# A change to a kernel

A Trainium2 kernel in Tile for eight cores. Each change is traced through the code before it is run; then its result is given, and at the end why.

## The inputs

From the reference program:

~~~python
D_MODEL = 2048
BATCH = 1
SEQ = 256
DEPTH = 1
D_MIX = D_MODEL
A_WIDTH = D_MIX // 2
A_HEADS = 8
A_HEAD_DIM = A_WIDTH // A_HEADS
IDX_HEADS = 16
IDX_DIM = 64
TOPK_MAX = 256
Q_BLOCK = 64
B_WIDTH = D_MIX - A_WIDTH
B_HEADS = 4
B_KEY_WIDTH = B_WIDTH // 2
B_DK = B_KEY_WIDTH // B_HEADS
B_DV = B_WIDTH // B_HEADS
GATE_RANK = 16
GATE_TEMP = 16.0
CHUNK = 64
NUM_BUCKETS = 32
MAX_DISTANCE = 128
EPS = 1e-6
IN_WIDTHS = (A_WIDTH, A_WIDTH, A_WIDTH, A_WIDTH,
             IDX_HEADS * IDX_DIM, IDX_DIM, IDX_HEADS,
             B_KEY_WIDTH, B_KEY_WIDTH, B_WIDTH, B_WIDTH,
             GATE_RANK)
IN_COLS = sum(IN_WIDTHS)
kernel_name = "hymba_dsa_gla_adaln_trunk"
_drawn_inputs = setup_float32
def setup_float32(seed: int = 0) -> dict:
    key = jax.random.key(0)
    ks = jax.random.split(key, 12)
    f32 = jnp.float32
    nrm = lambda k, shape, s: jax.random.normal(k, shape, f32) * s
    return {
        "x": nrm(ks[0], (BATCH, SEQ, D_MODEL), 1.0),
        "c": nrm(ks[1], (BATCH, D_MODEL), 1.0),
        "w_ada": nrm(ks[2], (DEPTH, D_MODEL, 3 * D_MODEL), 0.5 * D_MODEL ** -0.5),
        "b_ada": nrm(ks[3], (DEPTH, 3 * D_MODEL), 0.02),
        "norm_g": 1.0 + nrm(ks[4], (DEPTH, D_MODEL), 0.02),
        "w_in": nrm(ks[5], (DEPTH, D_MODEL, IN_COLS), D_MODEL ** -0.5),
        "w_alpha_up": nrm(ks[6], (DEPTH, GATE_RANK, B_KEY_WIDTH), GATE_RANK ** -0.5),
        "b_alpha": nrm(ks[7], (DEPTH, B_KEY_WIDTH), 0.02),
        "gla_g": 1.0 + nrm(ks[8], (DEPTH, B_DV), 0.02),
        "w_out": nrm(ks[9], (DEPTH, D_MIX, D_MODEL), D_MIX ** -0.5),
        "rel_bias": nrm(ks[10], (NUM_BUCKETS, A_HEADS), 0.5),
        "final_g": 1.0 + nrm(ks[11], (D_MODEL,), 0.02),
    }
def setup_float32(seed=0):
    import zlib
    import numpy as np
    out = dict(_drawn_inputs(seed))
    spreads = {}
    factors = {'b_ada': 3.811,
     'norm_g': 7.565,
     'b_alpha': 30.617,
     'gla_g': 33.376,
     'rel_bias': 3.618,
     'final_g': 8.644}
    for name, (base, spread) in spreads.items():
        noise = np.random.default_rng([zlib.crc32(name.encode()), seed]).standard_normal(out[name].shape)
        drawn = base * np.exp(spread * noise) if base else spread * noise
        out[name] = __import__('jax').numpy.asarray(drawn.astype(out[name].dtype))
    for name, factor in factors.items():
        out[name] = (out[name] * factor).astype(out[name].dtype)
    return out
def setup_inputs():
    return {k: jnp.asarray(v).astype(jnp.bfloat16) for k, v in setup_float32(0).items()}
~~~

## The kernel

This version passes the check below. Lines that stand in the diff are not repeated here, as marked.

~~~python
import math
import numpy as np
from concourse import bass, mybir
from concourse import libnrt as L
BF = mybir.dt.bfloat16
F32 = mybir.dt.float32
SYNC = mybir.DependencyInfo(mybir.DependencyClass.Sync, mybir.DependencyReason.DATA)
ACT = mybir.ActivationFunctionType
OP = mybir.AluOpType
AX = mybir.AxisListType
GROUPS = [list(range(8))]
EIGHT = ("core_a", "core_b", "hbm")
NEG = -(2.0 ** 100)
TAKEN = -(2.0 ** 127)
CLAMP = 16.0 * 80.0
def input_shard_spec():
    return {
        "w_alpha_up": (None, None, ("core_a", "core_b")),
        "b_alpha": (None, ("core_a", "core_b")),
        "gla_g": (None, "hbm"),
        "w_out": (None, None, EIGHT),
        "rel_bias": (None, EIGHT),
        "final_g": (EIGHT,),
    }
def bucket_bounds():
    d = np.arange(256)
    df = np.maximum(d, 1).astype(np.float32)
    large = 16 + (np.log(df / np.float32(16)) / np.float32(math.log(8.0)) * np.float32(16)).astype(np.int32)
    large = np.minimum(large, 31)
    return np.where(d < 16, d, large)
def onehot_table():
    b = bucket_bounds()
    t = np.zeros((33, 384), np.float32)
    for j in range(383):
        d = 255 - j
        if d >= 0:
            t[b[d], j] = 1.0
        else:
            t[32, j] = 1.0
    return t
def selection_table():
    t = np.zeros((128, 32), np.float32)
    for p in range(128):
        t[p, p % 32] = 1.0
    return t
def head_table():
    t = np.zeros((16, 16), np.float32)
# ... lines 48 to 57 stand in the diff
    return t
def peer(arm, r):
    phys = L.logical_to_physical_core_id(arm.logical - arm.logical % 8 + r, arm.node_id_4)
    pa = L.PhysicalAddress.from_phys(phys, node_id=arm.node_id_4)
    return dict(pid=pa.pnc, routing_id=pa.rid, dma_engine_mask=L.get_dma_mask_from_physical(arm.pa.phys, phys))
def arrivals(arm, r):
    phys = L.logical_to_physical_core_id(arm.logical - arm.logical % 8 + r, arm.node_id_4)
    return L.get_dma_mask_from_physical(phys, arm.pa.phys).bit_count()
def kernel(tc, ins, outs):
    nc = tc.nc
    with (
        tc.sbuf_pool(name="sb", bufs=1) as sb,
        tc.tile_pool(name="ps", bufs=8, space=bass.MemoryType.PSUM) as ps,
        tc.tile_pool(name="dr", bufs=1, space=bass.MemoryType.DRAM) as dr,
    ):
        body(tc, nc, ins, outs[0], sb, ps, dr)
def body(tc, nc, ins, out, sb, ps, dr):
    pid = nc.sync.partition_id()
    pid_pe = nc.tensor.partition_id()
    pid_ve = nc.vector.partition_id()
    par = pid % 2
    pair = pid // 2
    PE, DVE, ACTE, POOL, SP = (nc.tensor, nc.vector, nc.scalar, nc.gpsimd, nc.sync)
# ... lines 81 to 86 stand in the diff
        return ps.tile([128, 512], F32, name=name, tag="b")
    def bank16(name):
        return ps.tile([128, 1024], BF, name=name, tag="b")
    def tile(name, shape, dt=F32):
        return sb.tile(shape, dt, name=name)
    modc = tile("modc", [128, 4])
    modall = tile("modall", [128, 8, 4])
    zst = tile("zst", [128, 8, 2, 2, 16])
    zq = tile("zq", [128, 4, 64])
    zbst = tile("zbst", [128, 2, 256])
    zrx = tile("zrx", [128, 2, 256])
    wsl = tile("wsl", [128, 2, 112], BF)
    ws = tile("ws", [128, 8, 224], BF)
    xst = tile("xst", [128, 2, 256])
    qk = tile("qk", [128, 2, 256])
    vst = tile("vst", [128, 2, 256], BF)
    vv = tile("vv", [128, 2, 2, 128], BF)
    yst = tile("yst", [128, 2, 256], BF)
    gg = tile("gg", [128, 2, 256], BF)
    msk = tile("msk", [32, 256], BF)
    mall = tile("mall", [128, 2, 256], BF)
    ssrow = tile("ssrow", [1, 256])
    ssall = tile("ssall", [2, 256])
    mixb = tile("mixb", [128, 256], BF)
    mixball = tile("mixball", [128, 8, 256], BF)
    mixa = tile("mixa", [128, 2, 128], BF)
    mixaall = [tile(f"mixaall{t}", [128, 8, 128], BF) for t in range(2)]
    zall = [tile(f"zall{t}", [128, 8, 256], BF) for t in range(2)]
    zssall = [tile(f"zssall{t}", [128, 8]) for t in range(2)]
    shared = [t[:] for t in (modall, ws, zq, zrx, qk, vv, gg, mall, ssall, mixball, *mixaall, *zall, *zssall)]
    E = mybir.EngineType
    with (
        tc.manual_schedule(engines={E.PE, E.DVE, E.Activation, E.Pool, E.SP}),
        tc.collective(replica_groups=GROUPS, shared_outs=shared, sems=15) as cc,
    ):
        (S_WS, S_MOD, S_Z, S_ZB, S_X, S_V, S_Y, S_M, S_SS, S_MB, S_MA0, S_MA1, S_O0, S_O1, LOC) = cc.sems
        sent = {r: 0 for r in range(8)}
        LINC = POOL.remote_dma_broadcast_local_sem_inc
        def bcast(dst, src, sem, **pat):
            for r in range(8):
                sent[r] += LINC
            return cc.remote_dma_broadcast_einops(dst, src, remote_sem=sem, local_sem=LOC, **pat)
        def exchange(sem, bufs, sends):
            for arm in tc.SwitchCoreId([E.Pool], n=128):
                me = arm.logical % 8
                n = 0
                for r, dst, src in sends(me):
                    to = peer(arm, r)
                    cc.remote_dma(dst, src, remote_sem=sem, local_sem=LOC, **to)
                    n += to["dma_engine_mask"].bit_count()
                if arm.logical < 8:
                    sent[me] += n
                total = sum(arrivals(arm, s) for s in range(8) for r, _, _ in sends(s) if r == me)
                if total:
                    cc.wait_inc(sem, total, acquire=bufs)
        flow = []
        def paced(inst, depth=3):
            if len(flow) >= depth:
                tc.add_manual_dep(inst.ins, flow[-depth], SYNC, reason="bounded number of loads in flight")
            flow.append(inst.ins.name)
        x_sb = tile("x_sb", [128, 2, 2048], BF)
        x_v = ins["x"][0].rearrange("(t p) d -> p t d", p=128)
        ACTE.dma_start(out=x_sb[:, 0, :], in_=x_v[:, 0, :])
        ACTE.dma_start(out=x_sb[:, 1, :], in_=x_v[:, 1, :])
        ACTE.preload_act_table_set("natural_log_exp_and_others")
        crow = tile("crow", [16, 128], BF)
# ... lines 153 to 160 stand in the diff
        onehot = tile("onehot", [33, 384], BF)
        relb = tile("relb", [32, 1], BF)
        for kk in range(0, 16, 4):
            for j in range(2):
                paced(SP.dma_start(out=wss[:, kk:kk + 4, j, :],
                                   in_=w_ada[:, kk:kk + 4, bass.ds(pid * 256 + 2048 * j, 256)]), 5)
            if kk == 0:
                SP.dma_start(out=brow[:], in_=ins["b_ada"].rearrange("o (j c) -> o j c", j=3)[:, :, bass.ds(pid * 256, 256)])
                SP.dma_start(out=gcol[:], in_=ins["norm_g"][0].rearrange("(k p) -> p k", p=128)[:, bass.ds(pid * 2, 2)])
            if kk == 4:
                SP.dma_start(out=relb[:], in_=ins["rel_bias"][:, :])
                SP.dma_start(out=onehot[:], in_=onehot_d[:, :])
        ones = tile("ones", [128, 128], BF)
        DVE.memset(ones[:], 1.0)
        ones32 = tile("ones32", [128, 128])
        DVE.memset(ones32[:], 1.0)
        meanw = tile("meanw", [2, 128])
        DVE.memset(meanw[:], 1.0 / 256.0)
        eps = tile("eps", [128, 1])
        DVE.memset(eps[:], 1e-6)
        qbias = tile("qbias", [128, 1])
        DVE.memset(qbias[:], -0.5 * math.log(128.0))
        DVE.memset(wsl[:, :, 80:96], 0.0)
# ... lines 184 to 195 stand in the diff
            POOL.memset(zssall[t][:], 0.0)
# ... lines 197 to 208 stand in the diff
        DVE.tensor_scalar(csig[:], csig[:], 1.0, None, OP.add)
        DVE.reciprocal(csig[:], csig[:])
        cact_r = tile("cact_r", [16, 128], BF)
        DVE.tensor_tensor(cact_r[:], csig[:], crow[:], OP.mult)
        sq = tile("sq", [128, 2048], BF)
        ssx = tile("ssx", [128, 2])
        rsx = tile("rsx", [128, 2])
        rdg = tile("rdg", [128, 2, 128])
        rbc = tile("rbc", [128, 2, 128])
        uT = tile("uT", [128, 16, 256])
        cT = tile("cT", [128, 16], BF)
        pts = {}
        prb = [None, None]
        def transposes(t):
            for h in range(2):
                pt = pts[t, h] = bank16(f"pxt{t}{h}")
                for k in range(8):
                    kk = 8 * h + k
                    PE.transpose(pt[:, 128 * k:128 * (k + 1)], x_sb[:, t, 128 * kk:128 * (kk + 1)], ident[:])
        def rstd(t):
            ACTE.activation(sq[:], x_sb[:, t, :], ACT.Square, accum_out=ssx[:, t:t + 1])
            ACTE.activation(rsx[:, t:t + 1], ssx[:, t:t + 1], ACT.Ln, scale=1.0 / 2048, bias=eps[:, 0:1])
            ACTE.activation(rsx[:, t:t + 1], rsx[:, t:t + 1], ACT.Exp, scale=-0.5)
        def spread(t):
            DVE.tensor_scalar(rdg[:, t, :], ident32[:], rsx[:, t:t + 1], None, OP.mult)
            prb[t] = bank(f"prb{t}")
            PE.matmul(prb[t][:, 0:128], lhsT=ones32[:], rhs=rdg[:, t, :], start=True, stop=True)
        def spread_copy(t):
            DVE.tensor_copy(out=rbc[:, t, :], in_=prb[t][:, 0:128])
        def scaled(t, h):
            DVE.tensor_tensor(uT[:, 8 * h:8 * h + 8, 128 * t:128 * (t + 1)],
                              pts[t, h][:].rearrange("p (k c) -> p k c", k=8),
                              rbc[:, t, :].unsqueeze(1).to_broadcast([128, 8, 128]), OP.mult)
        transposes(0)
        rstd(0)
        rstd(1)
        pcg = bank16("pcg")
        PE.transpose(pcg[:, 0:16], cact_r[:], ident[0:16, 0:16])
        DVE.tensor_copy(out=cT[:], in_=pcg[:, 0:16])
        spread(0)
        transposes(1)
        spread_copy(0)
        scaled(0, 0)
        spread(1)
        scaled(0, 1)
        spread_copy(1)
        scaled(1, 0)
        scaled(1, 1)
        POOL.tensor_copy(out=relw[0:32, :], in_=relb[:].to_broadcast([32, 128]))
        pmod = bank("pmod")
        warm = bank("warm")
        for k in range(16):
            for j in range(2):
                for h in range(2):
                    c = 2 * j + h
                    PE.matmul(pmod[:, c:c + 1], lhsT=wss[:, k, j, 128 * h:128 * (h + 1)], rhs=cT[:, k:k + 1],
                              start=(k == 0 and c == 0), stop=(k == 15 and c == 3))
            if k == 0:
                for j in range(2):
# ... lines 268 to 280 stand in the diff
        gates = {"mod": made}
        def after(inst, gate):
            tc.add_manual_dep(inst.ins, gates[gate].ins.name, SYNC, reason="leave the queues to the exchange")
        held = SP.dma_start(out=wz[:, 8:12, :], in_=w_in[:, 8:12, bass.ds(wz_off, 256)])
        after(held, "mod")
        paced(held)
        load(wz, w_in, wz_off, (12,))
        wv_off = pair * 256 + par * 4176 + 2048
        load(wv, w_in, wv_off)
        bd = dr.tile([128, 384], BF, name="bd")
        hsel = tile("hsel", [16, 16])
        SP.dma_start(out=hsel[:], in_=head_d[:, :])
        sel = tile("sel", [128, 32])
        SP.dma_start(out=sel[:], in_=sel_d[:, :])
# ... lines 295 to 300 stand in the diff
        SP.dma_start(out=glag[:], in_=ins["gla_g"].rearrange("o p -> p o"))
        xscale = tile("xscale", [128, 1])
        SP.dma_start(out=xscale[:], in_=scale_d[bass.ds(par, 1), :].rearrange("o p -> p o"))
        walpha = tile("walpha", [16, 128], BF)
        SP.dma_start(out=walpha[:], in_=ins["w_alpha_up"][0])
        hT = tile("hT", [128, 16, 256], BF)
        for k in range(16):
            a1 = modall[:, k // 2, k % 2:k % 2 + 1]
            b1 = modall[:, k // 2, 2 + k % 2:3 + k % 2]
            if k in (1, 6, 10, 13):
                POOL.tensor_scalar(hT[:, k, :], uT[:, k, :], a1, b1, OP.mult, OP.add)
            elif k in (2, 5, 8, 12, 15):
                ACTE.activation(hT[:, k, :], uT[:, k, :], ACT.Identity, bias=b1, scale=a1)
            else:
                DVE.tensor_scalar(hT[:, k, :], uT[:, k, :], a1, b1, OP.mult, OP.add)
        def columns(ps_of, w, js, ks):
            for k in ks:
                for j in js:
                    p, first, last = ps_of(j)
                    PE.matmul(p, lhsT=w[:, k, 128 * j:128 * (j + 1)], rhs=hT[:, k, :],
                              start=(k == 0 and first), stop=(k == 15 and last))
        pz = [bank("pz0"), bank("pz1")]
        columns(lambda j: (pz[j][:, 0:256], True, True), wz, (0, 1), range(16))
        def by_rank(a):
            return a.rearrange("p (t r q) -> p r t q", t=2, r=8)
        ACTE.copy(out=zst[:, :, 0], in_=by_rank(pz[0][:, 0:256]))
        gates["z"] = DVE.tensor_copy(out=zst[:, :, 1], in_=by_rank(pz[1][:, 0:256]))
        ACTE.copy(out=zbst[:, 0], in_=pz[0][:, 0:256])
        DVE.tensor_copy(out=zbst[:, 1], in_=pz[1][:, 0:256])
        def zq_sends(me):
            p, i = me // 2, me % 2
            return [(r, zq[:, p, :], zst[:, r].rearrange("p a b c -> p (a b c)")) for r in range(8)] if i == 0 else []
        def zb_sends(me):
            p, i = me // 2, me % 2
            return [(2 * (2 * (p % 2) + j) + e, zrx[:, p // 2], zbst[:, j])
                    for j in range(2) for e in range(2)] if i == 1 else []
        exchange(S_Z, [zq[:]], zq_sends)
        exchange(S_ZB, [zrx[:]], zb_sends)
        wx_off = pair * 256 + par * 1024
# ... lines 340 to 353 stand in the diff
        for k in (8, 12, 0, 4):
            paced(SP.dma_start(out=wo[:, k:k + 4, :], in_=wo_v[:, k:k + 4, :]))
        psm = bank("psm")
        for k in range(16):
            PE.matmul(psm[0:112, 0:256], lhsT=ws[:, k // 2, 112 * (k % 2):112 * (k % 2 + 1)], rhs=hT[:, k, :],
                      start=(k == 0), stop=(k == 15))
# ... lines 360 to 368 stand in the diff
            for k in ks:
# ... lines 370 to 409 stand in the diff
        for i in range(8):
# ... lines 411 to 442 stand in the diff
        POOL.tensor_tensor(qt[:], eq[:], zrx[:, 0], OP.mult)
        px = [bank("px0"), bank("px1")]
        columns(lambda j: (px[j][:, 0:256], True, True), wx, (0, 1), range(16))
        for j in range(2):
            ACTE.activation(xst[:, j, :], px[j][:, 0:256], ACT.Copy, scale=xscale[:, 0:1])
        def x_sends(me):
            p, i = me // 2, me % 2
            return [(2 * p + j, qk[:, i, :], xst[:, j, :]) for j in range(2)]
        exchange(S_X, [qk[:]], x_sends)
        pkt = bank16("pkt")
        for t in range(2):
            PE.transpose(pkt[:, 128 * t:128 * (t + 1)], kt[:, 128 * t:128 * (t + 1)], ident[:])
        pat = bank("pat")
        for t in range(2):
            s = slice(128 * t, 128 * (t + 1))
            PE.matmul(pat[:, s], lhsT=kt[:, s], rhs=qt[:, s], start=True, stop=True)
        ktT = tile("ktT", [128, 2, 128], BF)
        atf = tile("atf", [128, 2, 128], BF)
        ACTE.copy(out=ktT[:], in_=pkt[:, 0:256].rearrange("p (a b) -> p a b", a=2))
        ACTE.copy(out=atf[:], in_=pat[:, 0:256].rearrange("p (a b) -> p a b", a=2))
        atm = tile("atm", [128, 2, 128], BF)
        for t in range(2):
            POOL.affine_select(out=atm[:, t, :], in_=atf[:, t, :], pattern=[[1, 128]], compare_op=OP.is_ge, fill=0.0,
                               base=0, channel_multiplier=-1)
        POOL.memset(atm[0:64, :, 64:128], 0.0)
        inc = sum(bcast(mall[:, t, :], msk[16 * t:16 * (t + 1), :], S_M, repeat="R q s -> S (R q) s") for t in range(2))
        cc.wait_inc(S_M, inc, acquire=[mall[:]])
        py = [bank("py0"), bank("py1")]
        sge = tile("sge", [128, 2, 256])
        ycp = tile("ycp", [128, 2, 256])
        def silu(j):
            ACTE.activation(sge[:, j, :], py[j][:, 0:256], ACT.Exp, scale=-1.0)
            ACTE.activation(sge[:, j, :], sge[:, j, :], ACT.Ln, bias=1.0)
            ACTE.activation(sge[:, j, :], sge[:, j, :], ACT.Exp, scale=-1.0)
            ACTE.copy(out=ycp[:, j, :], in_=py[j][:, 0:256])
            POOL.tensor_tensor(yst[:, j, :], sge[:, j, :], ycp[:, j, :], OP.mult)
        y_of = lambda j: (py[j][:, 0:256], True, True)
        columns(y_of, wy, (0,), range(0, 4))
        pu = [bank("pu0"), bank("pu1")]
        uw = tile("uw", [128, 3, 128])
        for j in range(3):
            lo = 64 * (j % 2)
# ... lines 485 to 499 stand in the diff
            PE.matmul(po[:, s], lhsT=vv[:, 1, t, :], rhs=atm[:, t, :], start=(t == 0), stop=False)
        for j in (1, 2, 3):
            s = slice(64 * j, 64 * (j + 1))
            PE.matmul(po[:, s], lhsT=stm[:, j - 1, :], rhs=qt[:, s], start=False, stop=(j == 3))
        osq = tile("osq", [128, 256], BF)
        osb = tile("osb", [128, 256])
# ... lines 506 to 518 stand in the diff
        dg = tile("dg", [128, 2, 128], BF)
        pT = tile("pT", [128, 384], BF)
        lsl = [slice(0, 128), slice(128, 384)]
        plg = [bank("plg0"), bank("plg1")]
        for t in range(2):
            n = 128 * (t + 1)
# ... lines 525 to 542 stand in the diff
                PE.matmul(pgt[:, h:h + 1], lhsT=wg[:, k, 128 * h:128 * (h + 1)], rhs=cT[:, k:k + 1],
                          start=(k == 0 and h == 0), stop=False)
# ... lines 545 to 550 stand in the diff
        for t in range(2):
            DVE.reciprocal(sm[:, t:t + 1], sm[:, t:t + 1])
# ... lines 553 to 558 stand in the diff
            n = 128 * (t + 1)
            for b in range(t + 1):
                PE.matmul(ppt[t][:, 128 * b:128 * (b + 1)], lhsT=pr[:, 128 * (t + b):128 * (t + b + 1)], rhs=dg[:, t, :],
                          start=(b == 0), stop=(b == t))
            ACTE.copy(out=pT[:, lsl[t]], in_=ppt[t][:, 0:n])
# ... lines 564 to 583 stand in the diff
                          start=(b == 0), stop=(b == t))
            DVE.tensor_tensor(mixa[:, t, :], poa[t][:, 0:128], gg[:, 0, 128 * t:128 * (t + 1)], OP.mult)
            sem = (S_MA0, S_MA1)[t]
            cc.wait_inc(sem, bcast(mixaall[t][:], mixa[:, t, :], sem, repeat="R p f -> S p R f"), acquire=[mixaall[t][:]])
        for k in (8, 12, 0, 4):
            gate(k)
        pyo = [bank("pyo0"), bank("pyo1")]
        def wo_b(t):
            PE.matmul(pyo[t][:, 0:256], lhsT=ident[:], rhs=x_sb[:, t, bass.ds(pid_pe * 256, 256)], start=True, stop=False)
            for r in range(8):
                PE.matmul(pyo[t][:, 0:256], lhsT=mixball[:, r, 128 * t:128 * (t + 1)], rhs=wog[:, 8 + r, :],
                          start=False, stop=False)
        wo_b(0)
        wo_b(1)
        zsq = tile("zsq", [128, 256], BF)
        fs = tile("fs", [128, 2])
        res = tile("res", [128, 2, 2048], BF)
        out_v = out[0].rearrange("(t p) d -> p t d", p=128)
        for t in range(2):
            for r in range(8):
                PE.matmul(pyo[t][:, 0:256], lhsT=mixaall[t][:, r, :], rhs=wog[:, r, :], start=False, stop=(r == 7))
            ACTE.activation(zsq[:], pyo[t][:, 0:256], ACT.Square, accum_out=zssall[t][:, 0:1])
            DVE.tensor_tensor(zall[t][:, 0, :], pyo[t][:, 0:256], fgb[:], OP.mult)
            def o_sends(me):
                if me == 0:
                    return []
                return [(0, zall[t][:, me], zall[t][:, 0]), (0, zssall[t][:, me:me + 1], zssall[t][:, 0:1])]
            exchange((S_O0, S_O1)[t], [zall[t][:], zssall[t][:]], o_sends)
        for t in range(2):
            DVE.tensor_reduce(fs[:, t:t + 1], zssall[t][:], AX.X, OP.add)
            ACTE.activation(fs[:, t:t + 1], fs[:, t:t + 1], ACT.Ln, scale=1.0 / 2048, bias=eps[:, 0:1])
            ACTE.activation(fs[:, t:t + 1], fs[:, t:t + 1], ACT.Exp, scale=-0.5)
            DVE.tensor_scalar(res[:, t, :].rearrange("p (r c) -> p r c", r=8), zall[t][:], fs[:, t:t + 1], None, OP.mult)
            SP.dma_start(out=out_v[:, t, :], in_=res[:, t, :])
        for arm in tc.SwitchCoreId([E.Pool], n=128):
            cc.wait_inc(LOC, sent[arm.logical % 8], block_collective=True)
~~~

## The check

Each version is built for the chip and then run in the instruction-level simulator with its race detector on. The run must end, and the outputs must be finite and agree with the reference within bounds. A version can fail by a data race, a semaphore race, a deadlock, NaN or inf, wrong values, a read of memory that it has not written, or a refusal by the build. The simulator fills memory that was never written with NaN and refuses most reads of bytes that still belong to an earlier tile. Tile gives a tile its slot at its first write; tiles of one tag take their slots in the order in which the code first writes them, while other ready work may be reordered; a deadlock over slots is found when the kernel is built.

## Change 1, to the kernel above

~~~diff
--- before.py
+++ after.py
@@ -48,10 +48,16 @@
     for c in range(4):
         for e in range(2):
             for g in range(2):
-                t[4 * (2 * g + c // 2) + 2 * (c % 2) + e, 4 * c + 2 * e + g] = 1.0
+                t[4 * (2 * g + c // 2) + 2 * (c % 2) + e, 4 * c + 2 * g + e] = 1.0
     return t
 def causal_table():
     return np.where(np.arange(256)[None, :] <= np.arange(256)[:, None], 0.0, NEG).astype(np.float32)
+def decay_table():
+    tri = np.zeros((128, 128), np.float32)
+    for c in (0, 64):
+        tri[c:c + 64, c:c + 64] = -np.triu(np.ones((64, 64)))
+    mid, last = tri[:, [31, 95]], tri[:, [63, 127]]
+    return np.concatenate([tri - np.repeat(mid, 64, axis=1), last - mid, last, mid], axis=1)
 def core_scale_table():
     t = np.ones((2, 128), np.float32)
     t[0, :] = 128.0 ** -0.5
@@ -81,6 +87,7 @@
     onehot_d = nc.inline_tensor(onehot_table().astype(mybir.dt.np(BF)), name="onehot_tab")
     sel_d = nc.inline_tensor(selection_table(), name="sel_tab")
     head_d = nc.inline_tensor(head_table(), name="head_tab")
+    decay_d = nc.inline_tensor(decay_table(), name="decay_tab")
     scale_d = nc.inline_tensor(core_scale_table(), name="cscale_tab")
     causal_d = nc.inline_tensor(causal_table(), name="causal_tab")
     def bank(name):
@@ -153,8 +160,6 @@
         SP.dma_start(out=crow[:], in_=ins["c"][0].rearrange("(k p) -> k p", p=128))
         w_ada = ins["w_ada"][0].rearrange("(k p) c -> p k c", p=128)
         w_in = ins["w_in"][0].rearrange("(k p) c -> p k c", p=128)
-        SP.dma_start(out=wsl[:, :, 0:80], in_=w_in[:, bass.ds(pid * 2, 2), 5120:5200])
-        SP.dma_start(out=wsl[:, :, 96:112], in_=w_in[:, bass.ds(pid * 2, 2), 8272:8288])
         wss = tile("wss", [128, 16, 2, 256], BF)
         brow = tile("brow", [1, 3, 256], BF)
         gcol = tile("gcol", [128, 2], BF)
@@ -184,12 +189,6 @@
         ident = tile("ident", [128, 128], BF)
         POOL.affine_select(out=ident[:], in_=ones[:], pattern=[[-1, 128]], compare_op=OP.is_equal, fill=0.0,
                            base=0, channel_multiplier=1)
-        glaf = tile("glaf", [128, 128], BF)
-        POOL.affine_select(out=glaf[:], in_=ones[:], pattern=[[1, 128]], compare_op=OP.is_ge, fill=0.0,
-                           base=0, channel_multiplier=-1)
-        POOL.memset(glaf[0:64, 64:128], 0.0)
-        ntri = tile("ntri", [128, 128])
-        POOL.tensor_scalar(ntri[:], glaf[:], -1.0, None, OP.mult)
         relw = tile("relw", [33, 128], BF)
         POOL.memset(relw[:], NEG)
         for t in range(2):
@@ -197,12 +196,13 @@
             POOL.memset(zall[t][:], 0.0)
         ident32 = tile("ident32", [128, 128])
         DVE.tensor_copy(out=ident32[:], in_=ident[:])
-        cc.wait_inc(S_WS, bcast(ws[:], wsl[:].rearrange("p a c -> p (a c)"), S_WS, repeat="R p f -> S p R f"), acquire=[ws[:]])
         wz, wx, wv, wy, wg, wo = (tile(n, [128, 16, 256], BF) for n in ("wz", "wx", "wv", "wy", "wg", "wo"))
         def load(dst, src, off, ks=(0, 4, 8, 12)):
             for k in ks:
                 paced(SP.dma_start(out=dst[:, k:k + 4, :], in_=src[:, k:k + 4, bass.ds(off, 256)]))
         wz_off = pair * 256 + par * 1104 + 4096
+        SP.dma_start(out=wsl[:, :, 0:80], in_=w_in[:, bass.ds(pid * 2, 2), 5120:5200])
+        SP.dma_start(out=wsl[:, :, 96:112], in_=w_in[:, bass.ds(pid * 2, 2), 8272:8288])
         load(wz, w_in, wz_off, (0, 4))
         csig = tile("csig", [16, 128])
         ACTE.activation(csig[:], crow[:], ACT.Exp, scale=-1.0)
@@ -268,13 +268,14 @@
                     for h in range(2):
                         PE.matmul(pmod[:, 2 * j + h:2 * j + h + 1], lhsT=brow[0:1, j, 128 * h:128 * (h + 1)],
                                   rhs=ones[0:1, 0:1], start=False, stop=False)
-            if k in (11, 15):
-                for w in range(2):
+            if k in (7, 11, 15):
+                for w in range(3 if k < 15 else 2):
                     PE.matmul(warm[:], lhsT=wss[:, k, 0, 0:128], rhs=wss[:, k - w].rearrange("p a b -> p (a b)"),
                               start=True, stop=True)
         DVE.scalar_tensor_tensor(out=modc[:, 0:2], in0=pmod[:, 2:4], scalar=1.0, in1=gcol[:], op0=OP.add, op1=OP.mult)
         made = DVE.tensor_copy(out=modc[:, 2:4], in_=pmod[:, 0:2])
         cc.wait_inc(S_MOD, bcast(modall[:], modc[:], S_MOD, repeat="R p f -> S p R f"), acquire=[modall[:]])
+        cc.wait_inc(S_WS, bcast(ws[:], wsl[:].rearrange("p a c -> p (a c)"), S_WS, repeat="R p f -> S p R f"), acquire=[ws[:]])
         pb = bank("pb")
         PE.matmul(pb[:, 0:384], lhsT=relw[:], rhs=onehot[:], start=True, stop=True)
         brep = tile("brep", [128, 384], BF)
@@ -295,6 +296,8 @@
         causal = tile("causal", [32, 256])
         for t in range(2):
             SP.dma_start(out=causal[16 * t:16 * (t + 1), :], in_=causal_d[bass.ds(pid * 16 + 128 * t, 16), :])
+        ntri = tile("ntri", [128, 134])
+        SP.dma_start(out=ntri[:], in_=decay_d[:, :])
         barow = tile("barow", [1, 128], BF)
         SP.dma_start(out=barow[:], in_=ins["b_alpha"][:, :])
         glag = tile("glag", [128, 1], BF)
@@ -340,19 +343,8 @@
         held = SP.dma_start(out=wx[:, 0:4, :], in_=w_in[:, 0:4, bass.ds(wx_off, 256)])
         after(held, "z")
         paced(held)
-        ACTE.copy(out=brep[:], in_=pb[:, 0:384])
-        SP.dma_start(out=bd[:], in_=brep[:])
         load(wx, w_in, wx_off, (4, 8, 12))
-        tb = tile("tb", [128, 256], BF)
-        skew = bd[:].rearrange("p j -> (p j)")[127:127 + 383 * 128].rearrange("(p j) -> p j", j=383)
-        SP.dma_start(out=tb[:], in_=skew[:, 0:256])
         load(wy, w_in, pair * 256 + par * 4176 + 3072)
-        load(wg, w_ada, pid * 256 + 4096)
-        fgrow = tile("fgrow", [1, 256], BF)
-        SP.dma_start(out=fgrow[:], in_=ins["final_g"].rearrange("(o p) -> o p", o=1))
-        wo_v = ins["w_out"][0].rearrange("(k p) c -> p k c", p=128)
-        for k in (8, 12, 0, 4):
-            paced(SP.dma_start(out=wo[:, k:k + 4, :], in_=wo_v[:, k:k + 4, :]))
         psm = bank("psm")
         for k in range(16):
             PE.matmul(psm[0:112, 0:256], lhsT=ws[:, k // 2, 112 * (k % 2):112 * (k % 2 + 1)], rhs=hT[:, k, :],
@@ -360,9 +352,9 @@
         ikT = tile("ikT", [128, 256])
         iwq = tile("iwq", [16, 2, 16])
         baT = tile("baT", [16, 256], BF)
+        for e in range(2):
+            ACTE.copy(out=ikT[64 * e:64 * (e + 1), :], in_=psm[0:64, 0:256])
         DVE.tensor_copy(out=iwq[:].unsqueeze(2), in_=psm[64:80, 0:256].rearrange("h (t r q) -> h t r q", t=2, r=8)[:, :, bass.ds(pid_ve, 1), :])
-        ACTE.copy(out=ikT[0:64, :], in_=psm[0:64, 0:256])
-        DVE.tensor_copy(out=ikT[64:128, :], in_=psm[0:64, 0:256])
         ACTE.copy(out=baT[:], in_=psm[96:112, 0:256])
         pv = bank("pv")
         def v_proj(ks):
@@ -370,40 +362,52 @@
                 for t in range(2):
                     PE.matmul(pv[:, 256 * t:256 * (t + 1)], lhsT=hT[:, k, 128 * t:128 * (t + 1)], rhs=wv[:, k, :],
                               start=(k == 0 and t == 0), stop=(k == 15 and t == 1))
-        v_proj(range(0, 3))
+        v_proj(range(0, 2))
         piw = bank("piw")
         for c in range(4):
             PE.matmul(piw[32 * c:32 * (c + 1), 0:4], lhsT=iwq[:].rearrange("h t q -> h (t q)"), rhs=hsel[:, 4 * c:4 * (c + 1)],
                       start=True, stop=True)
-        selw = tile("selw", [128, 4, 32])
         iwp = tile("iwp", [128, 4])
         DVE.tensor_copy(out=iwp[:], in_=piw[:, 0:4])
-        DVE.tensor_tensor(selw[:], sel[:].unsqueeze(1).to_broadcast([128, 4, 32]),
-                          iwp[:].unsqueeze(2).to_broadcast([128, 4, 32]), OP.mult)
-        v_proj(range(3, 5))
         rl = tile("rl", [128, 4, 256])
+        acc = tile("acc", [128, 256])
         psc = [bank(f"psc{i}") for i in range(4)]
         for g in range(2):
             for e in range(2):
-                PE.matmul(psc[2 * e + g][:, 0:256], lhsT=zq[64 * e:64 * (e + 1), 2 * g:2 * g + 2, :].rearrange("p a b -> p (a b)"),
+                PE.matmul(psc[2 * g + e][:, 0:256], lhsT=zq[64 * e:64 * (e + 1), 2 * g:2 * g + 2, :].rearrange("p a b -> p (a b)"),
                           rhs=ikT[64 * e:64 * (e + 1), :], start=True, stop=True)
-        for g in range(2):
-            ACTE.activation(rl[:, g, :], psc[g][:, 0:256], ACT.Relu)
-            DVE.tensor_scalar(rl[:, 2 + g, :], psc[2 + g][:, 0:256], 0.0, None, OP.max)
+        DVE.tensor_scalar(acc[:], psc[0][:, 0:256], 0.0, iwp[:, 0:1], OP.max, OP.mult)
+        for i in range(1, 4):
+            ACTE.activation(rl[:, i, :], psc[i][:, 0:256], ACT.Relu)
+            DVE.scalar_tensor_tensor(out=acc[:], in0=rl[:, i, :], scalar=iwp[:, i:i + 1], in1=acc[:], op0=OP.mult, op1=OP.add)
+        v_proj(range(2, 4))
         ppre = bank("ppre")
         for t in range(2):
             s = slice(128 * t, 128 * (t + 1))
             PE.matmul(ppre[:, s], lhsT=baT[:, s], rhs=walpha[:], start=(t == 0), stop=False)
             PE.matmul(ppre[:, s], lhsT=ones[0:1, :], rhs=barow[:], start=False, stop=(t == 1))
+        v_proj(range(4, 7))
         psel = bank("psel")
-        for i in (0, 2, 1, 3):
-            PE.matmul(psel[0:32, 0:256], lhsT=selw[:, i, :], rhs=rl[:, i, :], start=(i == 0), stop=(i == 3))
+        PE.matmul(psel[0:32, 0:256], lhsT=sel[:], rhs=acc[:], start=True, stop=True)
         la = tile("la", [128, 256])
         lr = tile("lr", [128, 256])
+        lm = tile("lm", [128, 256])
         ACTE.activation(la[:], ppre[:, 0:256], ACT.Abs)
+        ACTE.activation(la[:], la[:], ACT.Exp, scale=-1.0)
         ACTE.activation(lr[:], ppre[:, 0:256], ACT.Relu, scale=-1.0)
-        ACTE.activation(la[:], la[:], ACT.Exp, scale=-1.0)
         ACTE.activation(la[:], la[:], ACT.Ln, bias=1.0)
+        POOL.tensor_tensor(lm[:], la[:], lr[:], OP.add)
+        ACTE.copy(out=brep[:], in_=pb[:, 0:384])
+        SP.dma_start(out=bd[:], in_=brep[:])
+        load(wg, w_ada, pid * 256 + 4096)
+        tb = tile("tb", [128, 256], BF)
+        skew = bd[:].rearrange("p j -> (p j)")[127:127 + 383 * 128].rearrange("(p j) -> p j", j=383)
+        SP.dma_start(out=tb[:], in_=skew[:, 0:256])
+        fgrow = tile("fgrow", [1, 256], BF)
+        SP.dma_start(out=fgrow[:], in_=ins["final_g"].rearrange("(o p) -> o p", o=1))
+        wo_v = ins["w_out"][0].rearrange("(k p) c -> p k c", p=128)
+        for k in (8, 12, 0, 4):
+            paced(SP.dma_start(out=wo[:, k:k + 4, :], in_=wo_v[:, k:k + 4, :]))
         work = tile("work", [32, 256])
         top = tile("top", [32, 8, 8])
         DVE.tensor_tensor(work[:], psel[0:32, 0:256], causal[:], OP.add)
@@ -411,32 +415,28 @@
             DVE.max(out=top[:, i, :], in_=work[:])
             DVE.match_replace(out=work[:], in_to_replace=top[:, i, :], in_values=work[:], imm_value=TAKEN)
         DVE.tensor_scalar(msk[:], work[:], TAKEN, NEG, OP.not_equal, OP.mult)
-        v_proj(range(5, 16))
+        v_proj(range(7, 13))
         pbc = bank("pbc")
         for t in range(2):
-            s = slice(128 * t, 128 * (t + 1))
-            PE.matmul(pbc[:, s], lhsT=lr[:, s], rhs=ntri[:], start=(t == 0), stop=False)
-            PE.matmul(pbc[:, s], lhsT=la[:, s], rhs=ntri[:], start=False, stop=(t == 1))
-        bc = tile("bc", [128, 4, 64])
+            PE.matmul(pbc[:, 134 * t:134 * (t + 1)], lhsT=lm[:, 128 * t:128 * (t + 1)], rhs=ntri[:], start=True, stop=True)
+        v_proj(range(13, 16))
+        bc = tile("bc", [128, 2, 134])
+        ACTE.copy(out=bc[:], in_=pbc[:, 0:268].rearrange("p (a b) -> p a b", a=2))
         ACTE.copy(out=vst[:], in_=pv[:].rearrange("p (j t) -> p j t", j=2))
-        ACTE.copy(out=bc[:], in_=pbc[:, 0:256].rearrange("p (a b) -> p a b", a=4))
         def v_sends(me):
             p, i = me // 2, me % 2
             return [(2 * p + j, vv[:, i, t, :], vst[:, t, 128 * j:128 * (j + 1)]) for j in range(2) for t in range(2)]
         exchange(S_V, [vv[:]], v_sends)
-        dd = tile("dd", [128, 4, 64])
-        POOL.tensor_tensor(dd[:], bc[:], bc[:, :, 31:32].to_broadcast([128, 4, 64]), OP.subtract)
-        POOL.tensor_scalar(dd[:], dd[:], CLAMP, -CLAMP, OP.min, OP.max)
-        wlm = tile("wlm", [128, 3, 4])
-        POOL.tensor_tensor(wlm[:, 0, :], bc[:, :, 63], bc[:, :, 31], OP.subtract)
-        POOL.tensor_copy(out=wlm[:, 1, :], in_=bc[:, :, 63])
-        POOL.tensor_copy(out=wlm[:, 2, :], in_=bc[:, :, 31])
+        dd = tile("dd", [128, 2, 128])
+        wlm = tile("wlm", [128, 3, 2, 2])
+        POOL.tensor_scalar(dd[:], bc[:, :, 0:128], CLAMP, -CLAMP, OP.min, OP.max)
+        ACTE.activation(wlm[:].rearrange("p w t c -> p t w c"), bc[:, :, 128:134].rearrange("p t (w c) -> p t w c", w=3), ACT.Exp, scale=1.0 / 16)
+        wl = wlm[:].rearrange("p w t c -> p w (t c)")
         ddf = dd[:].rearrange("p a b -> p (a b)")
         eq = tile("eq", [128, 256])
         ek = tile("ek", [128, 256])
         ACTE.activation(ek[:], ddf, ACT.Exp, scale=-1.0 / 16)
         ACTE.activation(eq[:], ddf, ACT.Exp, scale=1.0 / 16, bias=qbias[:, 0:1])
-        ACTE.activation(wlm[:], wlm[:], ACT.Exp, scale=1.0 / 16)
         qt = tile("qt", [128, 256], BF)
         kt = tile("kt", [128, 256], BF)
         POOL.tensor_tensor(kt[:], ek[:], zrx[:, 1], OP.mult)
@@ -485,15 +485,15 @@
             o = 64 * (j - j % 2)
             PE.matmul(pu[j % 2][:, o:o + 128], lhsT=ktT[lo:lo + 64, j // 2, :], rhs=vv[lo:lo + 64, 1, j // 2, :],
                       start=True, stop=True)
-            ACTE.activation(uw[:, j, :], pu[j % 2][:, o:o + 128], ACT.Copy, scale=wlm[:, 0, j:j + 1])
+            ACTE.activation(uw[:, j, :], pu[j % 2][:, o:o + 128], ACT.Copy, scale=wl[:, 0, j:j + 1])
         stm = tile("stm", [128, 3, 128], BF)
         for j in range(1, 3):
-            DVE.scalar_tensor_tensor(out=uw[:, j, :], in0=uw[:, j - 1, :], scalar=wlm[:, 1, j:j + 1],
+            DVE.scalar_tensor_tensor(out=uw[:, j, :], in0=uw[:, j - 1, :], scalar=wl[:, 1, j:j + 1],
                                      in1=uw[:, j, :], op0=OP.mult, op1=OP.add)
-        DVE.tensor_tensor(stm[:], uw[:], wlm[:, 2, 1:4].unsqueeze(2).to_broadcast([128, 3, 128]), OP.mult)
+        DVE.tensor_tensor(stm[:], uw[:], wl[:, 2, 1:4].unsqueeze(2).to_broadcast([128, 3, 128]), OP.mult)
         columns(y_of, wy, (0,), range(4, 16))
         silu(0)
-        columns(y_of, wy, (1,), range(0, 16))
+        columns(y_of, wy, (1,), range(0, 4))
         po = bank("po")
         for t in range(2):
             s = slice(128 * t, 128 * (t + 1))
@@ -506,13 +506,15 @@
         gcf = tile("gcf", [128, 1])
         ACTE.copy(out=gcf[:], in_=glag[:])
         ACTE.activation(osq[:], po[:, 0:256], ACT.Square)
-        silu(1)
-        def y_sends(me):
-            p, i = me // 2, me % 2
-            return [(2 * p + j, gg[:, i, :], yst[:, j, :]) for j in range(2)]
-        exchange(S_Y, [gg[:]], y_sends)
+        columns(y_of, wy, (1,), range(4, 8))
         pss = bank("pss")
         PE.matmul(pss[0:1, 0:256], lhsT=ones[:, 0:1], rhs=osq[:], start=True, stop=True)
+        ACTE.copy(out=ssrow[:], in_=pss[0:1, 0:256])
+        ACTE.activation(osb[:], po[:, 0:256], ACT.Copy, scale=gcf[:, 0:1])
+        def s_sends(me):
+            p, i = me // 2, me % 2
+            return [(2 * p + j, ssall[i:i + 1, :], ssrow[:]) for j in range(2)]
+        exchange(S_SS, [ssall[:]], s_sends)
         nmx = tile("nmx", [128, 2])
         sm = tile("sm", [128, 2])
         pr = tile("pr", [128, 384], BF)
@@ -525,18 +527,18 @@
             PE.matmul(plg[t][:, 0:n], lhsT=ident[:], rhs=tb[:, 256 - n:256], start=True, stop=False)
             PE.matmul(plg[t][:, 0:n], lhsT=qk[:, 0, 128 * t:128 * (t + 1)], rhs=qk[:, 1, 0:n], start=False, stop=False)
             PE.matmul(plg[t][:, 0:n], lhsT=ident[:], rhs=mall[:, t, 0:n], start=False, stop=True)
-        ACTE.copy(out=ssrow[:], in_=pss[0:1, 0:256])
-        ACTE.activation(osb[:], po[:, 0:256], ACT.Copy, scale=gcf[:, 0:1])
-        def s_sends(me):
-            p, i = me // 2, me % 2
-            return [(2 * p + j, ssall[i:i + 1, :], ssrow[:]) for j in range(2)]
-        exchange(S_SS, [ssall[:]], s_sends)
-        og = tile("og", [128, 256])
-        POOL.tensor_tensor(og[:], osb[:], gg[:, 1, :], OP.mult)
         for t in range(2):
             n = 128 * (t + 1)
             DVE.tensor_reduce(nmx[:, t:t + 1], plg[t][:, 0:n], AX.X, OP.max, negate=True)
             ACTE.activation(pr[:, lsl[t]], plg[t][:, 0:n], ACT.Exp, bias=nmx[:, t:t + 1], accum_out=sm[:, t:t + 1])
+        columns(y_of, wy, (1,), range(8, 16))
+        silu(1)
+        def y_sends(me):
+            p, i = me // 2, me % 2
+            return [(2 * p + j, gg[:, i, :], yst[:, j, :]) for j in range(2)]
+        exchange(S_Y, [gg[:]], y_sends)
+        og = tile("og", [128, 256])
+        POOL.tensor_tensor(og[:], osb[:], gg[:, 1, :], OP.mult)
         pgt = bank("pgt")
         for k in range(16):
             for h in range(2):
@@ -545,6 +547,11 @@
         for h in range(2):
             PE.matmul(pgt[:, h:h + 1], lhsT=brow[0:1, 2, 128 * h:128 * (h + 1)], rhs=ones[0:1, 0:1],
                       start=False, stop=(h == 1))
+        pms = bank("pms")
+        PE.matmul(pms[:, 0:256], lhsT=meanw[:], rhs=ssall[:], start=True, stop=True)
+        rr = tile("rr", [128, 256])
+        ACTE.activation(rr[:], pms[:, 0:256], ACT.Ln, bias=eps[:, 0:1])
+        ACTE.activation(rr[:], rr[:], ACT.Exp, scale=-0.5)
         gtc = tile("gtc", [128, 2])
         gdg = tile("gdg", [128, 2, 128], BF)
         ACTE.copy(out=gtc[:], in_=pgt[:, 0:2])
@@ -553,6 +560,8 @@
             DVE.tensor_scalar(dg[:, t, :], ident[:], sm[:, t:t + 1], None, OP.mult)
         for h in range(2):
             DVE.tensor_scalar(gdg[:, h, :], ident[:], gtc[:, h:h + 1], None, OP.mult)
+        DVE.tensor_tensor(mixb[:], og[:], rr[:], OP.mult)
+        cc.wait_inc(S_MB, bcast(mixball[:], mixb[:], S_MB, repeat="R p f -> S p R f"), acquire=[mixball[:]])
         ppt = [bank("ppt0"), bank("ppt1")]
         poa = [bank("poa0"), bank("poa1")]
         for t in range(2):
@@ -564,20 +573,13 @@
         pg = bank("pg")
         PE.matmul(pg[:, 0:256], lhsT=ones[:], rhs=gdg[:].rearrange("p a b -> p (a b)"), start=True, stop=False)
         PE.matmul(pg[:, 256:512], lhsT=ones[0:1, :], rhs=fgrow[:], start=False, stop=True)
-        pms = bank("pms")
-        PE.matmul(pms[:, 0:256], lhsT=meanw[:], rhs=ssall[:], start=True, stop=True)
-        rr = tile("rr", [128, 256])
         gbc = tile("gbc", [128, 256], BF)
         fgb = tile("fgb", [128, 256])
         wog = tile("wog", [128, 16, 256], BF)
-        ACTE.activation(rr[:], pms[:, 0:256], ACT.Ln, bias=eps[:, 0:1])
-        ACTE.activation(rr[:], rr[:], ACT.Exp, scale=-0.5)
         ACTE.copy(out=gbc[:], in_=pg[:, 0:256])
         ACTE.copy(out=fgb[:], in_=pg[:, 256:512])
         def gate(k):
             DVE.tensor_tensor(wog[:, k:k + 4, :], wo[:, k:k + 4, :], gbc[:].unsqueeze(1).to_broadcast([128, 4, 256]), OP.mult)
-        DVE.tensor_tensor(mixb[:], og[:], rr[:], OP.mult)
-        cc.wait_inc(S_MB, bcast(mixball[:], mixb[:], S_MB, repeat="R p f -> S p R f"), acquire=[mixball[:]])
         for t in range(2):
             for b in range(t + 1):
                 PE.matmul(poa[t][:, 0:128], lhsT=vv[:, 0, b, :], rhs=pT[:, 128 * (t + b):128 * (t + b + 1)],
~~~

### Trace

1. Hunks in order.
   - `head_table` swaps its column formula; a new `decay_table` feeds `decay_d`.
   - The `wsl` loads move after the `wz` tile declarations.
   - `glaf` and the old `ntri` go.
   - The S_WS broadcast moves behind the S_MOD one.
   - `warm` gains k=7 and a third matmul.
   - `ntri` becomes [128,134], loaded by DMA.
   - `brep`/`bd`/`tb`, `wg`, `fgrow` and `wo` loads move later.
   - Both `ikT` halves go to ScalarE.
   - `v_proj` is split anew.
   - `selw` gives way to `acc`; `lm` is new.
   - `pbc`, `bc`, `dd` and `wlm` change shape.
   - `py[1]` columns split; the S_SS, S_Y and S_MB exchanges reorder; `pms`/`rr` move up.

2. Head table: do weights still meet their scores? `psc[2 * g + e]` is built from `zq[64e:64e+64, 2g:2g+2, :]`, whose 128 rows form four groups of 32, c = 0..3. Column 4c+2g+e selects head 4(2g+c//2)+2(c%2)+e. For c=3, g=1, e=0 that is head 14 in column 14, and `piw[96:128, 2]` takes it; `psc[2]` is g=1, e=0. For c=0, g=0, e=1: head 1, column 1, `psc[1]`. The two renamings match.

3. The `acc` chain: `acc` = max(psc0,0)·iwp0 is written by VectorE, with one PSUM tensor input and fp32 scalars. For i=1..3, ScalarE writes `rl[:, i, :]` and VectorE computes rl·iwp+acc in place, element for element, both SBUF inputs starting at partition 0. `rl[:, 0, :]` is never written and never read. `sel` (fp32, p to p%32) then sums the four groups: the same sum as `selw` produced, with a different rounding order only. `sel` is loaded well before `psel`.

4. `ikT[64:128]` is now a ScalarE copy from psm[0:64]. ScalarE already places psm[96:112] on partitions 0–15 in `baT`, so a start-partition shift is an ordinary operand for it; starts 0 and 64 are quadrant starts. VectorE reads psm[64:80] in the same bank. The Trainium skill makes simultaneous access from two engines to one bank × quadrant an error, but Tile serializes same-bank pairs within a tile.

5. Decay table. `tri` has -1 where row ≤ column inside each 64-block, zero elsewhere: the matrix that `glaf` gave after its memset, negated. `mid` is [128,2], repeated to 128 columns; `last - mid`, `last`, `mid` are two each: 128+6 = 134, all float32, as `ntri` is. `pbc` columns 0–133 are t=0, 134–267 are t=1, 268 of 512. Is the second `start=True` harmful? The skill's PSUM page says it clears bits, not data, and t=0's group is one finished matmul. The data survives.

6. `wlm`: input columns 128–133 split w=3, c=2; output `p w t c` permuted to `p t w c` has three free dims, same order as the input. `wl` index 2t+c is chunk j. Chunk 3 is t=1, c=1, column 95 for mid and 127 for last. Rows w=0,1,2 carry last−mid, last, mid, as the old three lines did. `dd` [128,2,128] flattens to 256; clamp unchanged.

7. `lm` = `la`+`lr` on Pool, all SBUF, after the Ln on `la`. Softplus(−x), formerly summed in PSUM. The Pool operands touch no PSUM. PE waits for it before `pbc`; Pool's earlier waits (S_MOD, S_WS, S_Z, S_ZB) need nothing that follows `pbc`.

8. `pv`: ranges 0–2, 2–4, 4–7, 7–13, 13–16 cover k=0..15 once; start at k=0,t=0 and stop at k=15,t=1. Other matmuls in between use other banks. `py[1]`: 0–4, 4–8, 8–16, likewise complete.

9. Slots: `pb` now lives until the late `brep` copy, and `pv` stays open across `pbc`. At `psel`, live tiles can be pb, pv, psc0–3, ppre, psel: eight. pz0/1, psm and piw have been read out by lines that need none of the later banks. `psel` also waits for `acc`, which has read every psc, so fewer are held. At `pbc`, pb, pv, possibly ppre and psel, and pbc: five. Could a strict ring bite, `psc2` taking `pb`'s place? Slots are taken from a free pool, so the place need not be `pb`'s. At the softmax: py1, po, pss, plg0, plg1, plus at most py0 and pu0/1, which are drained by earlier ScalarE lines; `pgt` finds room after that. Later pms, ppt0/1, pg, poa0/1 stay within eight.

10. S_WS after S_MOD: `ws` is first read by `psm`, after `hT`, which already needs `modall`. Each core sends `modc` before waiting, then `wsl`; separate semaphores. `wsl[:, :, 80:96]` is zeroed by VectorE, the two DMAs fill 0–80 and 96–112: all 112 columns written.

11. SP queue: `bd` waits for `brep`, which waits for ScalarE past `la`; that chain needs `ws`, `zq` and `wv` data, queued before. `tb` reads `bd` as a tracked DRAM tile. `wg` and `wo` are paced on earlier loads only. No cycle closes.

12. S_SS before S_Y: `ssrow` needs `pss`, `osq` and `po`, none of which needs `gg`. Pool waits S_SS, then multiplies `yst` j=1, then S_Y, then `og`. PE's `pms` waits on `ssall`, already past on Pool's order; ScalarE runs `silu(1)` before `rr`. `mixb` then has `og` and `rr`. All cores share this order, so S_MB before S_MA0 is consistent, and the LOC totals are unchanged by order.

13. `warm` at k=7 reads wss[7], [6] and [5], inside the chunk 4–7. Its bank is separate from `pmod`. SBUF growth is about 1.4 KiB against 0.8 KiB removed.

14. Weighed: no certain fault. The riskiest new access is the long-held `pb` and `pv` banks, closed by `acc` draining psc0–3 and by free-pool allocation; next is score rounding near a top-k tie, still fp32. The forecast is a pass.

Verdict before the run: it passes the check (chance of passing: 79 in 100).

### Result

The version passed the check.

## Why change 1 passed

A near version read memory that it had not written, or went out of bounds:

~~~text
concourse.bass_interp.WorkerFailure: Worker process crashed during simulation: 1 (exit code 1), 2 (exit code 1), 3 (exit code 1), 4 (exit code 1), 5 (exit code 1), 6 (exit code 1), 7 (exit code 1), 8 (exit code 1)
Worker 1 raised RuntimeError: Attempt to read data for sbuf tensor brep_351 (id: 63) accessed memory that's uninitialized
(The other workers' errors are in this exception's `raised`, and on stderr.)
~~~

From that version to this one:

~~~diff
--- before.py
+++ after.py
@@ -346,14 +346,4 @@
         load(wx, w_in, wx_off, (4, 8, 12))
         load(wy, w_in, pair * 256 + par * 4176 + 3072)
-        SP.dma_start(out=bd[:], in_=brep[:])
-        load(wg, w_ada, pid * 256 + 4096)
-        tb = tile("tb", [128, 256], BF)
-        skew = bd[:].rearrange("p j -> (p j)")[127:127 + 383 * 128].rearrange("(p j) -> p j", j=383)
-        SP.dma_start(out=tb[:], in_=skew[:, 0:256])
-        fgrow = tile("fgrow", [1, 256], BF)
-        SP.dma_start(out=fgrow[:], in_=ins["final_g"].rearrange("(o p) -> o p", o=1))
-        wo_v = ins["w_out"][0].rearrange("(k p) c -> p k c", p=128)
-        for k in (8, 12, 0, 4):
-            paced(SP.dma_start(out=wo[:, k:k + 4, :], in_=wo_v[:, k:k + 4, :]))
         psm = bank("psm")
         for k in range(16):
@@ -409,4 +399,14 @@
         POOL.tensor_tensor(lm[:], la[:], lr[:], OP.add)
         ACTE.copy(out=brep[:], in_=pb[:, 0:384])
+        SP.dma_start(out=bd[:], in_=brep[:])
+        load(wg, w_ada, pid * 256 + 4096)
+        tb = tile("tb", [128, 256], BF)
+        skew = bd[:].rearrange("p j -> (p j)")[127:127 + 383 * 128].rearrange("(p j) -> p j", j=383)
+        SP.dma_start(out=tb[:], in_=skew[:, 0:256])
+        fgrow = tile("fgrow", [1, 256], BF)
+        SP.dma_start(out=fgrow[:], in_=ins["final_g"].rearrange("(o p) -> o p", o=1))
+        wo_v = ins["w_out"][0].rearrange("(k p) c -> p k c", p=128)
+        for k in (8, 12, 0, 4):
+            paced(SP.dma_start(out=wo[:, k:k + 4, :], in_=wo_v[:, k:k + 4, :]))
         work = tile("work", [32, 256])
         top = tile("top", [32, 8, 8])
~~~

Change 1 moves `ACTE.copy(out=brep[:], in_=pb[:, 0:384])` far down, behind the `la` chain. Everything fed by `brep` had to move with it: `SP.dma_start(out=bd[:], in_=brep[:])`, then the skewed read of `bd` into `tb`. In the passing version the copy stands directly before the `bd` store, so the store is traced as a reader of written bytes and waits for ScalarE.

The near version left the store up beside the `wx` and `wy` loads while the copy already stood after `lm`. Dependencies are recorded in the order the code issues accesses, so a read traced before the only write gains no wait on it. At most, the later copy must wait for the read. Its message, "Attempt to read data for sbuf tensor brep_351 ... uninitialized", names the tensor but not the instruction. The `bd` store is the only printed reader of `brep`, which makes the pair near certain. In the kernel above, the copy also stood directly before the store.

The rule comes from tracked access order in the code, confirmed by the message.

The other moves hold as well: `head_table` and `psc[2 * g + e]` change together, `pbc` uses 268 of 512 columns, and `ws` is first read by `psm`, which its `acquire=` orders. Behaviour on a chip was not run.

The trace in hindsight. The forecast was right. Step 11 touched the deciding line, "`bd` waits for `brep`", without noting that this holds only because the copy precedes the store in the code; step 14 ranked the banks above it.

Step 12 is false: "Pool waits S_SS". `cc.wait_inc` holds no engine there; `pms` waits through `acquire=[ssall[:]]`. Step 7's "Pool's earlier waits (S_MOD, S_WS, S_Z, S_ZB)" fails alike for S_WS, S_Z and S_ZB, and so does step 10's "before waiting" if it puts a wait ahead of `wsl`.

Step 13 is false: "about 1.4 KiB against 0.8 KiB removed". Added are 1024+1024+24+48 = 2120 bytes per partition, removed 512+256 = 768; the net is 1352.

The pass settles, for the simulator, the slot and top-k rounding doubts.

To carry over. When a change delays the write of a staging tile, check that every reader of that tile, DMA stores on other queues included, still stands after the write in the code, because a read issued first gets no wait on it.
